# A change to a kernel

A Trainium2 kernel in Tile. Each change is traced through the code before it is run; then its result is given, and at the end why.

## The inputs

From the reference program:

~~~python
D_MODEL = 1024
BATCH = 1
SEQ = 256
DEPTH = 1
N_META = 16
EPS = 1e-6
BLOCK = 128
D_RNN = D_MODEL
RG_BLOCKS = 8
RG_BS = D_RNN // RG_BLOCKS
CONV_W = 4
RG_C = 8.0
MLA_HEADS = 16
Q_LORA = 384
KV_LORA = 256
QK_NOPE = 64
QK_ROPE = 32
V_DIM = 64
ROPE_BASE = 10000.0
PEER_HEADS = 8
PEER_NKEYS = 128
PEER_EXPERTS = PEER_NKEYS * PEER_NKEYS
PEER_QDIM = 256
PEER_TOPK = 16
IN_SIZES = (D_RNN, D_RNN, Q_LORA, KV_LORA, QK_ROPE, D_MODEL, D_MODEL)
IN_SPLITS = tuple(int(s) for s in np.cumsum(IN_SIZES)[:-1])
D_IN = int(sum(IN_SIZES))
DEPTH_2 = 2
N_A_LAYERS = DEPTH_2 // 2
N_B_LAYERS = DEPTH_2 - N_A_LAYERS
D_FF = ((8 * D_MODEL // 3) + 127) // 128 * 128
CONV_WIDTH = 31
HEAD_DIM = 128
N_HEADS = D_MODEL // HEAD_DIM
MOBA_BLOCK = 256
MOBA_TOPK = 3
Q_CHUNK = 32
RMS_EPS = 1e-6
LN_EPS = 1e-5
MACARON_WEIGHT = 0.5
NEG_INF = -1e30
_drawn_inputs = setup_inputs
def setup_inputs(seed=0):
    out = dict(first_inputs(seed))
    for name, value in second_inputs(seed + 1).items():
        if name != "x":
            out[name + "_2"] = value
    return out
def setup_inputs(seed=0):
    import zlib
    import numpy as np
    out = dict(_drawn_inputs(seed))
    spreads = {}
    factors = {'norm1_g': 3.36,
     'rg_ba': 8.0,
     'rg_bx': 6.246,
     'q_norm_g': 6.457,
     'kv_norm_g': 6.664,
     'final_g': 4.05,
     'ffn_norm_post_2': 3.606,
     'mix_norm_pre_2': 3.025,
     'mix_norm_post_2': 2.845,
     'conv_ln_b_2': 2.671,
     'kv_norm_2': 4.657,
     'norm2_g': 5.156,
     'conv_b_in_2': 4.89,
     'conv_b_dw_2': 3.556}
    for name, (base, spread) in spreads.items():
        noise = np.random.default_rng([zlib.crc32(name.encode()), seed]).standard_normal(out[name].shape)
        drawn = base * np.exp(spread * noise) if base else spread * noise
        out[name] = __import__('jax').numpy.asarray(drawn.astype(out[name].dtype))
    for name, factor in factors.items():
        out[name] = (out[name] * factor).astype(out[name].dtype)
    return out
~~~

## The kernel

This version passes the check below. Parts that the changes do not touch are left out, as marked.

~~~python
import math
from contextlib import ExitStack
import numpy as np
import concourse.bass as bass
import concourse.tile as tile
from concourse import mybir
F32 = mybir.dt.float32
F32R = mybir.dt.float32r
BF16 = mybir.dt.bfloat16
I32 = mybir.dt.int32
U32 = mybir.dt.uint32
AF = mybir.ActivationFunctionType
ALU = mybir.AluOpType
AX = mybir.AxisListType
PSUM = bass.MemoryType.PSUM
D = 1024
NM = 16
T = 256
TT = NM + T
NFF = 11
# ... lines 21 to 31 left out
ZFROM = 8
ZN = 16
NTAP = (16, 16, 16, 16)
PLAN = "w0 w1 d64 p6: w2 d32 p7:20 s1 s2 s0 s6 q7:20 d999 t5:2 s7 r5:2 w3 s3 s4 s5"
# ... lines 36 to 54 left out
def _body(nc, tc, ctx, a, out, dbg):
    def pool(stack, name, bufs=1, space=None):
        cm = tc.tile_pool(name=name, bufs=bufs) if space is None else tc.tile_pool(name=name, bufs=bufs, space=space)
# ... lines 58 to 60 left out
    def dump(name, ap):
        if dbg is not None and name in dbg:
            nc.sync.dma_start(dbg[name], ap)
    def stop(name):
        if dbg is not None and dbg.get("stop") == name:
# ... lines 66 to 70 left out
    def load_const(name, shape, src, dt=F32):
        t = gp.tile(shape, dt, name=name)
        nc.sync.dma_start(t, src)
        return t
    def x_tile():
        return gp.tile([128, D], F32, name="x", tag="x", bufs=2)
    X = [x_tile() for _ in range(2)]
# ... lines 78 to 83 stand in the diff
    small = pool(ctx, "small")
    class Stream:
        def __init__(self):
            self.pools = [(gp, 2, 3)]
            self.gate = None
            self.calls = 0
# ... lines 90 to 95 left out
        def units(self, src, alloc=None, eng=None, behind=None):
# ... lines 97 to 102 left out
            dst = raw[:, :n]
            if len(src.shape) == 3:
                dst = dst.rearrange("p (c w) -> p c w", c=src.shape[1])
            nc.sync.dma_start(dst, src)
            self.calls += 1
            if self.aside is not None:
                self.aside(self.calls)
            res = []
            h = n // 2
            for u in range(2):
                mine = alloc.pop(0) if alloc else None
                if mine is not None:
# ... lines 115 to 122 left out
                if self.gate is not None:
                    after(i, self.gate)
                self.last = (eng or nc.vector).tensor_tensor(out=lo, in0=r, in1=hi.bitcast(F32), op=ALU.subtract)
                if behind is not None:
                    after(self.last, behind)
                res.append((hi, lo))
            return res
    st = Stream()
    def after(i, j):
        tc.add_manual_dep(i.ins, j.ins.name, mybir.DependencyInfo(mybir.DependencyClass.NoSync, mybir.DependencyReason.DATA), reason="order")
    class Half:
        def __init__(self, tiles, k):
            self.tiles, self.k = tiles, k
        def __getitem__(self, idx):
            p, c, s = idx
            if isinstance(c, slice):
                b = c.start // 4
                assert (c.stop - 1) // 4 == b
# ... lines 141 to 145 left out
    def mm2(o, wp, x, c, first, last):
        v = x[0].tiles[c // 4][:, c % 4].rearrange("p k t -> p (k t)")
        if last:
            nc.tensor.matmul(o[:, 0:256], wp[1], v[:, 0:256], start=False, stop=False)
        nc.tensor.matmul(o, wp[0], v, start=first, stop=last)
        if not last:
            nc.tensor.matmul(o[:, 0:256], wp[1], v[:, 0:256], start=False, stop=False)
# ... lines 153 to 158 stand in the diff
        (wh, wl), (xh, xl) = wp, xp
        nc.tensor.matmul(o, wh, xh, start=first, stop=False)
        nc.tensor.matmul(o, wh, xl, start=False, stop=False)
        nc.tensor.matmul(o, wl, xh, start=False, stop=last)
    def split_to(hi, lo, src):
        split_to.last = nc.scalar.activation(hi, src, AF.Copy)
        nc.vector.tensor_tensor(out=lo, in0=src, in1=hi.bitcast(F32), op=ALU.subtract)
    def rstd(parts, n, wk, rows=128, mul=None, eps=EPS):
        k = len(parts)
        ss = small.tile([128, 2], F32, name="ss", tag="ss", bufs=4)
        for i, p in enumerate(parts):
            sq = wk.tile([128, D], BF16, name="sq", tag="sq", bufs=1)
            nc.scalar.activation(sq[:rows, :p.shape[-1]], p, AF.Square, accum_out=ss[:rows, i:i + 1])
        r = small.tile([128, 1], F32, name="rs", tag="rs", bufs=4)
        if k == 2:
            nc.vector.tensor_tensor(out=r[:rows], in0=ss[:rows, 0:1], in1=ss[:rows, 1:2], op=ALU.add)
# ... lines 175 to 177 left out
        m = 1.0 if mul is None else mul ** -2
        nc.vector.tensor_scalar(r[:rows], src[:rows, 0:1], m / n, m * eps, ALU.mult, ALU.add)
        r2 = small.tile([128, 1], F32, name="rr", tag="rr", bufs=6)
        nc.gpsimd.tensor_tensor(out=r2[:rows], in0=r[:rows], in1=mhalf[:rows], op=ALU.pow)
        return r2
    def gain(i, wk, n=D, src=None, bufs=2):
        g = wk.tile([128, n], F32, name="gain", tag=f"gain{n}", bufs=bufs)
        s = a["gains"][i] if src is None else src
        nc.sync.dma_start(g, s.partition_broadcast(128))
        return g
    def transposes(src, nblk, dst_fn, rows=128):
        for b in range(0, nblk, 4):
            n = min(4, nblk - b)
            p = ps("pt")
            for j in range(n):
                nc.tensor.transpose(p[:, j * rows:(j + 1) * rows], src[:rows, (b + j) * 128:(b + j + 1) * 128], ident[:rows, :rows])
            v = p[:, :n * rows].rearrange("p (b t) -> p b t", b=n)
            dst_fn(b, n, v)
    def to_pair(hi, lo, off, n):
        def fn(b, k, v):
            split_to(hi[:, b:b + k, off:off + n], lo[:, b:b + k, off:off + n], v)
# ... lines 199 to 212 stand in the diff
            p = [ps(tag) for _ in range(2)]
            for u, pair in enumerate(st.units(src)):
                wh, wl = cut(pair, 4)
                for cc in range(4):
                    c = u * 4 + cc
                    for ob in range(2):
                        s = slice(ob * 128, ob * 128 + 128)
# ... lines 220 to 223 left out
    def gemm_rows(lhs, srcs, tail=2, alloc=None, order=None, fill=None):
# ... lines 225 to 227 left out
        def go(c, pair, t, halves=(0, 1)):
            for half in halves:
                s = slice(half * 512, half * 512 + 512)
                mm3(acc[t][half], (lhs[0][:, c, t * 128:(t + 1) * 128], lhs[1][:, c, t * 128:(t + 1) * 128]),
                    (pair[0][:, s], pair[1][:, s]), c == 0, c == n - 1)
        def walk():
            if order:
                done = [pair for src in srcs for pair in src]
                yield from ((i, done[c]) for i, c in enumerate(order))
                return
            for r, src in enumerate(srcs):
                for u, pair in enumerate(src if isinstance(src, list) else st.units(src, alloc)):
                    yield 2 * r + u, pair
        for c, pair in walk():
# ... lines 242 to 244 left out
            if c >= n - tail:
                late.append((c, pair))
# ... lines 247 to 252 left out
    def xt_tile():
        return gp.tile([128, 8, 256], F32R, name="xT", tag="xT", bufs=2)
    with ExitStack() as s1:
        bp = pool(s1, "b1")
        def S(shape, dt=F32, name="S"):
            t = bp.tile([128, 2200], dt, name=name, tag="S", bufs=13)
# ... lines 259 to 263 left out
                v = v.rearrange("p (c w) -> p c w", c=shape[1])
            return v
        def tmp(name, shape, bufs=2, dt=F32):
            return bp.tile(shape, dt, name=name, tag=name, bufs=bufs)
        zero = tmp("zero", [128, 512], 1)
# ... lines 269 to 277 stand in the diff
        ident = load_const("ident", [128, 128], a["ident"])
        def S_ws():
            return S([128, 2, 1024], F32R, "wsS")
        n1 = (S([128, 8, TT], F32R, "n1h"), S([128, 8, TT], F32R, "n1l"))
        tiles = ((0, NM), (NM, 128), (NM + 128, 128))
        norm_T(X[0], g1, n1[0], n1[1], NM, bp)
        wcq = st.units(a["wcq"][0])
        nc.sync.dma_start(X[1], a["x"][128:256])
        wcq += st.units(a["wcq"][1], [S_ws] * 2)
        xm = S([128, D], F32, "xm")
        nc.sync.dma_start(xm[:NM], a["meta"])
        wckv = [u for i in range(2) for u in st.units(a["wckv"][i], [S_ws] * 2)]
        gq = gain(None, bp, 384, a["qg"], 1)
        gk = gain(None, bp, 256, a["kvg"], 1)
# ... lines 292 to 297 left out
        def latent(w, width, i, tag):
            p = ps(tag)
            s = slice(lhs_cols(i), lhs_cols(i) + 128)
# ... lines 301 to 307 left out
        norm_T(X[1], g1, n1[0], n1[1], NM + 128, bp)
        r = rstd([xm[:NM]], D, bp, NM)
# ... lines 310 to 320 left out
        def conv_step(b):
            o = xc[:, b, :]
            nc.vector.tensor_scalar(o, xp[:, b, 0:TT], pv[:, P_CW, b:b + 1], pv[:, P_CB, b:b + 1], ALU.mult, ALU.add)
            for k in range(1, 4):
                nc.vector.scalar_tensor_tensor(out=o, in0=xp[:, b, k:k + TT], scalar=pv[:, P_CW + k, b:b + 1], in1=o, op0=ALU.mult, op1=ALU.add)
            split_to(xch[:, b, :], xcl[:, b, :], o)
        def small_pair(k, n):
            t = gp.tile([128, 2048], F32R, name="lat", tag="xT", bufs=2)
# ... lines 329 to 331 left out
        def rope_rows(dst1, dst2, x1, x2, ri, n, heads, eng=None):
# ... lines 333 to 344 left out
            eng.tensor_tensor(out=dst2, in0=v[2], in1=v[0], op=ALU.add)
        krT = tmp("krT", [128, TT], 1)
        def ev_ckv(i, p):
            o, n = tiles[i]
            r = rstd([p[:n, 0:256]], 256, bp, n)
# ... lines 350 to 362 left out
        def ev_cq(i, p):
            r = rstd([p], 384, bp)
# ... lines 365 to 368 left out
        def gr(i):
            if not ggl:
                ggl.append(S([128, 8, T], F32, "gg"))
# ... lines 372 to 381 left out
        nc.vector.tensor_scalar(sden, az, 2.0, None, ALU.add)
# ... lines 383 to 454 left out
        def vals(i):
# ... lines 456 to 461 left out
            for half in range(2):
# ... lines 463 to 467 left out
                dst = vM[:, half * 512:half * 512 + 512] if i == 0 else vA[:, i - 1, half * 512:half * 512 + 512]
# ... lines 469 to 521 left out
        iota = load_const("iota", [128, 128], a["iota"])
# ... lines 523 to 529 left out
        def soft(g, t):
# ... lines 531 to 537 left out
            for j in range(4):
# ... lines 539 to 541 left out
                nc.vector.tensor_tensor_reduce(sc[:, j, :], sp[:, :nk], ms, 1.0, -3e38, ALU.add, ALU.max, mxv[:, j:j + 1])
            nc.vector.tensor_scalar(mxv, mxv, -scale, None, ALU.mult)
            for j in range(4):
                exps.append(nc.scalar.activation(sc[:, j, :], sc[:, j, :], AF.Exp, bias=mxv[:, j:j + 1], scale=scale, accum_out=rsum[:, j:j + 1]))
# ... lines 546 to 549 left out
        def weigh(g, t, sc, rsum, scm):
# ... lines 551 to 568 left out
            for h in range(4):
                for j in range(nt):
                    s = slice((4 * g + h) * 64, (4 * g + h + 1) * 64)
# ... lines 572 to 574 left out
        def sigmoids(v):
            for b in range(0, 8, 4):
                after(nc.scalar.activation(v[:, b:b + 4, :], v[:, b:b + 4, :], AF.Sigmoid), exps[-1])
# ... lines 578 to 590 left out
        for i in range(8):
# ... lines 592 to 605 left out
            if i == 0:
                after(exps[0], last_gelu)
        assert next(rsteps, 0) == 0
# ... lines 609 to 618 left out
        def ev_att(b, p):
            nc.vector.tensor_tensor(out=sga[:, b, :], in0=p, in1=sga[:, b, :], op=ALU.mult)
            nc.vector.tensor_tensor(out=sga[:, b, :], in0=sga[:, b, :], in1=sgr[:, b, :], op=ALU.add)
            split_to(mT[0][:, b, :], mT[1][:, b, :], sga[:, b, :])
        if dbg is not None:
# ... lines 624 to 626 left out
        g2 = gain(G_NORM2, bp, bufs=1)
        acc, late = gemm_rows(mT, rows_src(a["wout"], 4), 8, [None] * 3 + [S_ws] * 5)
        xT = joined(xt_tile)
        def finish(t):
            for half in range(2):
                s = slice(half * 512, half * 512 + 512)
                nc.vector.tensor_tensor(out=X[t][:, s], in0=X[t][:, s], in1=acc[t][half], op=ALU.add)
            r = rstd([X[t][:, 0:512], X[t][:, 512:]], D, bp)
            norm_T(X[t], g2, xT[0], xT[1], t * 128, bp, r=r)
        finish(0)
        st.gate = split_to.last
# ... lines 638 to 644 stand in the diff
        cp = pool(s2, "peer")
        C = cp.tile([128, 128, T], F32, name="C")
        qT = C[:, 40:56, :]
        keys = C[:, 56:58, 0:128]
        sc = [C[:, 96:112, 128:256], C[:, 80:96, 128:256]]
        nc.sync.dma_start(keys, a["keys"])
        idT = cp.tile([128, 3, 128], F32, name="idT")
        niota = cp.tile([128, 128], F32, name="niota")
        nc.vector.tensor_scalar(niota, iota, -1.0, None, ALU.mult)
        Tv = C[:, 112:120, 192:224].rearrange("p h (s k) -> p h s k", s=2)
        If = C[:, 120:128, 192:224].rearrange("p h (s k) -> p h s k", s=2)
        Iu = C[:, 120:128, 192:224].bitcast(U32).rearrange("p h (s k) -> p h s k", s=2)
        cand = C[:, 104:112, 0:NCAND]
        cidx = C[:, 104:112, 64:64 + NCAND]
        eq = C[:, 112:128, 128:128 + NCAND]
        tsv = C[:, 112:120, 224:240]
        posu = C[:, 120:128, 224:240].bitcast(U32)
        posf = C[:, 120:128, 240:256]
        wks = [cp.tile([128, 128], F32, name=f"wk{i}") for i in range(2)]
        sl = cp.tile([128, 3, 8, 16], F32, name="sl")
        sli = cp.tile([128, 2, 128], I32, name="sli")
        def bc(v, k):
            return v.unsqueeze(3).to_broadcast([128, v.shape[1], v.shape[2], k])
        def G(i):
            after(i, st.last)
        def routing(t):
            V = nc.vector
            for s in range(16):
# ... lines 673 to 675 left out
                G(V.max(Tv[:, h, k, 0:8], src))
                V.max_index(Iu[:, h, k, 0:8], Tv[:, h, k, 0:8], src)
                V.match_replace(wk1, Tv[:, h, k, 0:8], src, -3.4e38)
                yield 0.5
                G(V.max(Tv[:, h, k, 8:16], wk1))
                V.max_index(Iu[:, h, k, 8:16], Tv[:, h, k, 8:16], wk1)
                yield 0.35
            V.tensor_copy(If, Iu)
            V.tensor_scalar(If[:, :, 0, :], If[:, :, 0, :], 128.0, None, ALU.mult)
            yield 0.6
            for src, dst in ((Tv, cand), (If, cidx)):
                for i0, ni, nj, o in CAND:
                    d = dst[:, :, o:o + ni * nj].rearrange("p h (i j) -> p h i j", i=ni)
                    V.tensor_tensor(out=d, in0=bc(src[:, :, 0, i0:i0 + ni], nj),
                                    in1=src[:, :, 1, 0:nj].unsqueeze(2).to_broadcast([128, 8, ni, nj]), op=ALU.add)
                yield 1.6
            for h in range(8):
                c = cand[:, h, :]
                wk1 = wks[h % 2]
                G(V.max(tsv[:, h, 0:8], c))
# ... lines 696 to 699 left out
                yield 0.8
            V.tensor_copy(posf, posu)
            fidx = sl[:, 0]
            for h in range(8):
                G(V.tensor_tensor(out=eq, in0=posf[:, h, :].unsqueeze(2).to_broadcast([128, 16, NCAND]),
                                  in1=iota[:, :NCAND].unsqueeze(1).to_broadcast([128, 16, NCAND]), op=ALU.is_equal))
                yield 0.9
                G(V.tensor_tensor(out=eq, in0=eq, in1=cidx[:, h, :].unsqueeze(1).to_broadcast([128, 16, NCAND]), op=ALU.mult))
                V.tensor_reduce(fidx[:, h, :], eq, AX.X, ALU.add)
                yield 1.8
            f2 = fidx.rearrange("p h k -> p (h k)")
            V.tensor_copy(sli[:, 0], f2)
            V.tensor_scalar(sli[:, 1], sli[:, 0], 127, None, ALU.bitwise_and)
            V.tensor_scalar(sli[:, 0], sli[:, 0], 7, None, ALU.logical_shift_right)
            V.tensor_scalar(sl[:, 0].rearrange("p h k -> p (h k)"), sli[:, 0], -1.0, None, ALU.mult)
            V.tensor_copy(sl[:, 1].rearrange("p h k -> p (h k)"), sli[:, 1])
            yield 0.8
            e = sl[:, 2]
# ... lines 718 to 720 left out
            V.tensor_reduce(sm, e, AX.X, ALU.add)
            V.reciprocal(sm, sm)
            V.tensor_tensor(out=e, in0=e, in1=sm.unsqueeze(2).to_broadcast([128, 8, 16]), op=ALU.mult)
            yield 0.6
            p = ps("pt")
            for j in range(3):
                nc.tensor.transpose(p[:, j * 128:(j + 1) * 128], sl[:, j].rearrange("p h k -> p (h k)"), ident)
            nc.scalar.activation(idT, p[:, :384].rearrange("p (j t) -> p j t", j=3), AF.Copy)
            yield 0.1
        tok = cp.tile([128, 2], I32, name="tok")
        tokf = cp.tile([128, 1], F32, name="tokf")
        nc.gpsimd.iota(tok, [[128, 2]], base=0, channel_multiplier=1)
        nc.vector.tensor_copy(tokf, tok[:, 0:1])
        gate = cp.tile([128, 8, 16], F32, name="gate")
        slot = cp.tile([128, 8, 16], I32, name="slot")
        Tv1, If1 = (cp.tile([128, 2, 16], F32, name=n) for n in ("Tv1", "If1"))
        Iu1 = cp.tile([128, 2, 16], U32, name="Iu1")
# ... lines 738 to 743 stand in the diff
        def routing_by_head(h):
            V = nc.vector
            for k in range(2):
                src = sc[0][:, 2 * h + k, :]
                wk1 = wkh[k]
                G(V.max(Tv1[:, k, 0:8], src))
                V.max_index(Iu1[:, k, 0:8], Tv1[:, k, 0:8], src)
                V.match_replace(wk1, Tv1[:, k, 0:8], src, -3.4e38)
                yield 0.6
                G(V.max(Tv1[:, k, 8:16], wk1))
                V.max_index(Iu1[:, k, 8:16], Tv1[:, k, 8:16], wk1)
                yield 0.4
            V.tensor_scalar(If1[:, 0, :], Iu1[:, 0, :], 128.0, tokf, ALU.mult, ALU.add)
            V.tensor_scalar(If1[:, 1, :], Iu1[:, 1, :], 128.0 * 128, None, ALU.mult)
            for src, dst in ((Tv1, cand1), (If1, cidx1)):
                for i0, ni, nj, o in CAND:
                    d = dst[:, o:o + ni * nj].rearrange("p (i j) -> p i j", i=ni)
                    V.tensor_tensor(out=d, in0=src[:, 0, i0:i0 + ni].unsqueeze(2).to_broadcast([128, ni, nj]),
                                    in1=src[:, 1, 0:nj].unsqueeze(1).to_broadcast([128, ni, nj]), op=ALU.add)
                yield 0.7
            wk1 = wkh[0]
            G(V.max(tsv1[:, 0:8], cand1))
# ... lines 766 to 775 left out
            yield 0.9
            G(V.tensor_tensor(out=eqh, in0=posf1.unsqueeze(2).to_broadcast([128, 16, NCAND]),
                              in1=iota[:, :NCAND].unsqueeze(1).to_broadcast([128, 16, NCAND]), op=ALU.is_equal))
            yield 0.9
            G(V.tensor_tensor(out=eqh, in0=eqh, in1=cidx1.unsqueeze(1).to_broadcast([128, 16, NCAND]), op=ALU.mult))
            yield 0.9
            G(V.tensor_reduce(fid1, eqh, AX.X, ALU.add))
            V.tensor_copy(slot[:, h, :], fid1)
            V.reciprocal(sm, sm)
            V.tensor_scalar(e, e, sm, None, ALU.mult)
            yield 1.2
# ... lines 787 to 792 stand in the diff
            oh = x_tile().rearrange("p (q w) -> p q w", q=4)
            G(nc.vector.tensor_tensor(out=oh[:, :, 0:128], in0=iota.unsqueeze(1).to_broadcast([128, 4, 128]),
                                      in1=idT[:, 1, t0 - 128:t0 - 124].unsqueeze(2).to_broadcast([128, 4, 128]), op=ALU.is_equal))
            for k in range(4):
                t = t0 + k - 128
                o = oh[:, k, 128:256]
                if k < NACT:
                    nc.scalar.activation(o, iota, AF.Abs, bias=idT[:, 0, t:t + 1])
                    nc.scalar.activation(o, o, AF.Relu, bias=idT[:, 2, t:t + 1], scale=-4.0)
                else:
                    G(nc.vector.tensor_scalar(o, niota, idT[:, 0, t:t + 1], idT[:, 2, t:t + 1], ALU.is_equal, ALU.mult))
            p = ps("pm")
            for k in range(4):
                nc.tensor.matmul(p[:, k * 128:(k + 1) * 128], oh[:, k, 0:128], oh[:, k, 128:256], start=True, stop=True)
            v = p.rearrange("p (q a) -> p a q", q=4)
            cs = C[:, 0:bound, t0:t0 + 4]
# ... lines 809 to 814 stand in the diff
            other = routing(1)
            for h in range(8):
                yield h, 0.0
                for c in routing_by_head(h):
                    yield h, c
                if h:
                    yield 8, 0.0
                share = 0.0
                while 1 <= h < 6 and share < 12.2:
                    c = next(other, None)
                    if c is None:
                        break
                    share += c * RC
# ... lines 828 to 834 stand in the diff
        todo = work()
        spent = [0.0]
        nxt = [next(todo)]
        def advance(limit, heads=9):
            while nxt[0] is not None and nxt[0][0] < heads and spent[0] < limit:
# ... lines 840 to 854 left out
        for r in range(8):
            gemm_i([a["wpq"][r]], xT, ev_q(r), T)
            if r:
                scores(r - 1)
            if r == 1:
                for t in range(2):
                    nc.sync.dma_start(xd[:, t, :], X[t])
        for n in range(64):
            p = ps("pa")
            for u, pair in enumerate(st.units(a["peer_u"][n])):
                wh, wl = cut(pair, 8)
                for c in range(8):
                    mm3(p[:, u * 256:(u + 1) * 256], (wh[:, c, :], wl[:, c, :]), (xT[0][:, c, :], xT[1][:, c, :]), c == 0, c == 7)
# ... lines 868 to 870 left out
            cn = C[:, 2 * n:2 * n + 2, :]
            done = Scattered.done
            if done:
                hb = cp.tile([128, 2, 128], F32, name="hb", tag="hb", bufs=2)
                nc.scalar.activation(hb[:, :, :done], v[:, :, T - done:], AF.Gelu_apprx_tanh)
                nc.vector.tensor_tensor(out=cn[:, :, T - done:], in0=hb[:, :, :done], in1=cn[:, :, T - done:], op=ALU.mult)
# ... lines 877 to 883 stand in the diff
        ch = {}
        def vgo(ai, pair, t):
            c = ch[ai // 4]
            for half in range(2):
                s = slice(half * 512, half * 512 + 512)
# ... lines 889 to 900 stand in the diff
        gated_c(0)
        def coef(g):
            ch[g] = gp.tile([128, 2, 4, T], F32R, name="ch", tag="xT", bufs=2)
            split_to(ch[g][:, 0], ch[g][:, 1], C[:, 4 * g:4 * g + 4, :])
            if g + 1 < 32:
                gated_c(g + 1)
        for n in range(60):
            if n % 2 == 0:
                coef(n // 2)
            for u, pair in enumerate(st.units(pvv[n])):
# ... lines 911 to 914 left out
    with ExitStack() as s3:
        bp = pool(s3, "b2")
        st.pools.append((bp, 1, 5))
        st.reset()
        def tmp(name, shape, bufs=2, dt=F32):
            return bp.tile(shape, dt, name=name, tag=name, bufs=bufs)
        def t256(name):
            return bp.tile([128, 256], F32, name=name, tag="t256", bufs=7)
        def Q(shape, dt=F32, name="Q"):
            t = bp.tile([128, 2048], dt, name=name, tag="Q", bufs=5)
# ... lines 925 to 931 left out
        def post(t, acc, g, mul):
            r = rstd(acc, D, bp, mul=mul)
            ys = []
            for half in range(2):
                y = tmp("y", [128, 512])
                nc.vector.tensor_tensor(out=y, in0=acc[half], in1=g[:, half * 512:half * 512 + 512], op=ALU.mult)
                ys.append(y)
            for half, y in enumerate(ys):
                s = slice(half * 512, half * 512 + 512)
                nc.vector.scalar_tensor_tensor(out=X[t][:, s], in0=y, scalar=r, in1=X[t][:, s], op0=ALU.mult, op1=ALU.add)
        def run(fs):
            for f in fs or ():
                f()
                run.last = split_to.last
        def gated(src, gate=True):
            st.gate = run.last if gate and GATE else None
            u = st.units(src)
            st.gate = None
            return u
        class Pre:
# ... lines 952 to 960 stand in the diff
            nx = nxt()
            guw, dnw, hh, hT = {}, {}, {}, {}
            pd = None
            def GU(tl, f):
                p = {t: ps("pm") for t in tl}
                for c in range(8):
                    pair = cut(guw[f][c // 2], 2)
                    for t in tl:
                        ts_ = slice(t * 128, t * 128 + 128)
                        mm3(p[t], (xT[0][:, c, ts_], xT[1][:, c, ts_]), (pair[0][:, c % 2, :], pair[1][:, c % 2, :]), c == 0, c == 7)
                for t in tl:
# ... lines 972 to 978 stand in the diff
                    hT[f] = tuple(tmp(f"hT{k}", [128, 2, T], 2, F32R) for k in range(2))
                return hT[f]
            def TR(t, f):
                hp = hpair(f)
                transposes(hh[t, f], 2, to_pair(hp[0], hp[1], t * 128, 128))
            def GT(f):
                p = {(b, j): ps("pt" if j else "pm") for b in range(2) for j in range(2)}
                for c in range(8):
                    pair = cut(guw[f][c // 2], 2)
                    for j in range(2):
                        for b in range(2):
                            s = slice(j * 256 + b * 128, j * 256 + b * 128 + 128)
                            mm2(p[b, j], (pair[0][:, c % 2, s], pair[1][:, c % 2, s]), xT, c, c == 0, c == 7)
                hp = hpair(f)
                sg, h = [t256("sg") for _ in range(2)], [t256("hh") for _ in range(2)]
                for b in range(2):
                    halves(sg[b], p[b, 0])
                    nc.scalar.activation(sg[b], sg[b], AF.Silu)
                for b in range(2):
                    halves(h[b], p[b, 1])
                for b in range(2):
                    nc.vector.tensor_tensor(out=h[b], in0=h[b], in1=sg[b], op=ALU.mult)
                    split_to(hp[0][:, b, :], hp[1][:, b, :], h[b])
            def DN(t, f, hs=(0, 1)):
                hp = hT[f]
                ts_ = slice(t * 128, t * 128 + 128)
# ... lines 1005 to 1007 left out
                for b, half in order:
                    pair = dnw[f][b]
                    s = slice(half * 512, half * 512 + 512)
# ... lines 1011 to 1014 left out
            last = NFF - 1
            def load_dn(f):
                dnw[f] = st.units(w[f, 2])
            load(0)
            load(1, True)
            for t in range(2):
                for f in range(2):
                    GU((t,), f)
# ... lines 1023 to 1029 left out
            for f in range(2, last):
# ... lines 1031 to 1035 left out
            f = last
            load(f)
            load_dn(f - 1)
            GU((0,), f)
            DN(0, f - 1)
            load_dn(f)
# ... lines 1042 to 1049 stand in the diff
            run(p0)
            DN(1, f, (1,))
            post(1, pd[1], gpost, 0.5)
            return nx.xT, nx(1)
        def q_tile():
            return Q([128, 8, 256], F32R, "xT2")
        late = []
        for n in range(60, 64):
            for u, pair in enumerate(st.units(pvv[n])):
                vgo(2 * n + u, pair, 0)
                late.append((2 * n + u, pair))
        hres = Q([128, 2, D], F32, "hres")
        nc.sync.dma_start(hres, xd)
        gf = gain(G_FINAL, bp, bufs=3)
        nx = Pre([(G_FPRE, q_tile)])
        X = [x_tile() for _ in range(2)]
        def finish2(t):
            for half in range(2):
                s = slice(half * 512, half * 512 + 512)
                nc.vector.tensor_tensor(out=X[t][:, s], in0=hres[:, t, s], in1=acc[t][half], op=ALU.add)
            r = rstd([X[t]], D, bp)
            nc.vector.scalar_tensor_tensor(out=X[t], in0=X[t], scalar=r, in1=gf, op0=ALU.mult, op1=ALU.mult)
            return nx(t)
        p0 = finish2(0)
        for ai, pair in late:
            vgo(ai, pair, 1)
        run(p0)
        pend = finish2(1)
        xT, = nx.xT
        dump("b1", X[0])
        stop("b1")
        (xT,), pend = ffn(0, xT, lambda: Pre([(G_MPRE + 0, q_tile)]), pend)
        dump("f0", X[0])
# ... lines 1083 to 1085 left out
        pw = gp.tile([128, 2048], F32, name="pw", tag="xT", bufs=2).rearrange("p (k t) -> p k t", k=8)
# ... lines 1087 to 1094 left out
        def in_turn(i):
            if "pe" in turn:
                after(i, turn["pe"])
# ... lines 1098 to 1117 left out
        def taps(lane):
            bank = ps("pa")
            for j, (b, k0, k1) in enumerate(lane):
                if k0 == k1:
                    return
                dst = t256("part") if k0 else cv[:, b, :]
                parts.setdefault(b, []).append(dst)
                acc = bank[:, j % 2 * T:j % 2 * T + T]
                for k in range(k0, k1):
                    u, o, w = uslot(b)[:, k:k + T], dst if k == k1 - 1 else acc, pv[:, P_DW + k, b:b + 1]
                    if k > k0:
                        nc.vector.scalar_tensor_tensor(out=o, in0=u, scalar=w, in1=acc, op0=ALU.mult, op1=ALU.add)
                    elif k == 0:
                        nc.vector.tensor_scalar(o, u, w, pv[:, P_DB, b:b + 1], ALU.mult, ALU.add)
                    else:
                        nc.vector.tensor_scalar(o, u, w, None, ALU.mult)
                    yield
        def taps_pool(b, slot, n):
# ... lines 1136 to 1139 left out
            for k in range(2, n, 4):
                m = min(4, n - k)
                win = bass.AP(tensor=u.tensor, offset=u.offset + k, ap=[u.ap[0], [1, m], [1, T]])
                nc.gpsimd.tensor_tensor(out=pr[:, :m, :], in0=win, in1=pv[:, P_DW + k:P_DW + k + m, b:b + 1].to_broadcast([128, m, T]), op=ALU.mult)
                for i in range(0, m, 2):
                    c = min(2, m - i)
                    turn["pool"] = nc.gpsimd.tensor_tensor(out=acc[:, :c, :], in0=acc[:, :c, :], in1=pr[:, i:i + c, :], op=ALU.add)
# ... lines 1147 to 1157 left out
        def glu(b, pa, pg, o, n):
            sg = t256("sg")
# ... lines 1160 to 1165 left out
        nx = Pre([(G_FPRE + 1, q_tile)])
        rows = Q([128, 2, D], F32, "rows")
        bst = small.tile([128, 2, 4, 6], F32, name="bst")
        order = []
# ... lines 1170 to 1182 left out
        def stats(b):
# ... lines 1184 to 1198 left out
            for t in range(2):
                dst = rows[:, t, f * 128:(f + n) * 128]
# ... lines 1201 to 1300 left out
        p0 = nx(0)
# ... lines 1302 to 1305 left out
        xT, = nx.xT
        dump("conv", X[0])
        stop("conv")
        (xT,), pend = ffn(1, xT, lambda: Pre([(G_FPRE + 2, xt_tile)]), pend)
# ... lines 1310 to 1313 left out
        def G8(n):
            return gp.tile([128, 2048], F32, name="g8", tag="xT", bufs=2).rearrange("p (c w) -> p c w", c=n)
# ... lines 1316 to 1318 left out
        def ev_copy(dst, scale):
            def fn(b, p):
                nc.scalar.activation(dst[:, b, :], p, AF.Copy, scale=scale)
# ... lines 1322 to 1333 left out
        def soft2(g, t):
            nk = 128 * (t + 1)
            sc = (tmp("xn", [128, D], 1) if t else tmp("y", [128, 512]))[:, :4 * nk].rearrange("p (h k) -> p h k", h=4)
# ... lines 1337 to 1339 left out
            for j in range(4):
# ... lines 1341 to 1343 left out
                nc.vector.tensor_tensor_reduce(sc[:, j, :], sp[:, :nk], av, 1.0, -3e38, ALU.add, ALU.max, mxv[:, j:j + 1])
# ... lines 1345 to 1363 left out
        def weigh2(g, t, v, rsum):
            po = ps("pm")
            for h in range(4):
                hs = slice((4 * g + h) * 128, (4 * g + h + 1) * 128)
# ... lines 1368 to 1373 left out
        def values(t):
            acc = [ps("pa") for _ in range(2)]
            for n, src in enumerate(rows_src(a["wv"], 4)):
                for u, pair in enumerate(st.units(src)):
                    c = 2 * n + u
                    for half in range(2):
                        s = slice(half * 512, half * 512 + 512)
# ... lines 1381 to 1385 left out
        gemm_i([a["wk"][i] for i in range(4)], xkv, ev_copy(kT, 1.0), T)
# ... lines 1387 to 1407 left out
        gpost = gain(G_MPOST + 1, bp, bufs=3)
        nx = Pre([(G_FPRE + 3, q_tile)])
        post(0, acc[0], gpost, None)
        p0 = nx(0)
        late()
        run(p0)
        post(1, acc[1], gpost, None)
        pend = nx(1)
        xT, = nx.xT
        dump("attn", X[0])
# ... lines 1418 to 1424 stand in the diff
        ffn(3, xT, NoPre, pend)
def pack(i):
    g = {k: np.asarray(v) for k, v in i.items()}
    f32 = np.float32
    def cols(w, width=256):
# ... lines 1430 to 1441 left out
    wk = g["w_ukv"][0].reshape(2, 128, 16, 128)
    d["wkn"] = np.ascontiguousarray(wk[..., :64].transpose(1, 0, 2, 3)).reshape(128, -1)
    d["wkv"] = np.ascontiguousarray(wk[..., 64:].transpose(1, 0, 2, 3)).reshape(128, -1)
# ... lines 1445 to 1470 left out
    d["wk"] = cols(g["w_kv_2"][:, :1024])
# ... lines 1472 to 1475 left out
    d["iota"] = np.broadcast_to(np.arange(128, dtype=f32), (128, 128))
# ... lines 1477 to 1499 left out
~~~

## The check

Each version is built for the chip and then run in the instruction-level simulator with its race detector on. The run must end, and the outputs must be finite and agree with the reference within bounds. A version can fail by a data race, a semaphore race, a deadlock, NaN or inf, wrong values, a read of memory that it has not written, or a refusal by the build. The simulator fills memory that was never written with NaN and refuses most reads of bytes that still belong to an earlier tile. Tile gives a tile its slot at its first write; tiles of one tag take their slots in the order in which the code first writes them, while other ready work may be reordered; a deadlock over slots is found when the kernel is built.

## Change 1, to the kernel above

~~~diff
--- before.py
+++ after.py
@@ -78,6 +78,7 @@
     dp = pool(ctx, "dram", space=bass.MemoryType.DRAM)
     xd = dp.tile([128, 2, D], F32, name="xd")
     gd = dp.tile([128, 128 * 128], F32, name="gd")
+    gd4 = dp.tile([128, 128 * 128], F32, name="gd4")
     nc.sync.dma_start(X[0], a["x"][0:128])
     mhalf = gp.tile([128, 1], F32, name="mhalf")
     nc.vector.memset(mhalf, -0.5)
@@ -153,6 +154,9 @@
     def halves(out, p):
         nc.scalar.activation(out, p[:, 256:512], AF.Copy)
         return nc.vector.tensor_tensor(out=out, in0=p[:, 0:256], in1=out, op=ALU.add)
+    def wait_for(i, js):
+        for j in js:
+            tc.add_manual_dep(i.ins, j.ins.name, mybir.DependencyInfo(mybir.DependencyClass.Sync, mybir.DependencyReason.DATA), reason="same elements")
     def cut(pair, c):
         return tuple(v.rearrange("p (c w) -> p c w", c=c) for v in pair)
     def mm3(o, wp, xp, first, last):
@@ -199,14 +203,16 @@
         return fn
     def norm_T(src, g, hi, lo, off, wk, rows=128, r=None):
         norm_only(src, g, wk, rows, r, (hi, lo, off))()
-    def norm_only(src, g, wk, rows, r, dst):
+    def norm_only(src, g, wk, rows, r, dst, behind=None):
         hi, lo, off = dst
         if r is None:
             r = rstd([src], D, wk, rows)
         xn = wk.tile([128, D], F32, name="xn", tag="xn", bufs=1)
         for half in range(2):
             s = slice(half * 512, half * 512 + 512)
-            nc.vector.scalar_tensor_tensor(out=xn[:rows, s], in0=src[:, s], scalar=r[:rows], in1=g[:rows, s], op0=ALU.mult, op1=ALU.mult)
+            i = nc.vector.scalar_tensor_tensor(out=xn[:rows, s], in0=src[:, s], scalar=r[:rows], in1=g[:rows, s], op0=ALU.mult, op1=ALU.mult)
+            if behind is not None:
+                after(i, behind)
         return lambda: transposes(xn, 8, to_pair(hi, lo, off, rows), rows)
     def gemm_i(srcs, rhs, evac, n, off=0, tag="pa"):
         for r, src in enumerate(srcs):
@@ -269,9 +275,10 @@
         nc.gpsimd.memset(zero, 0.0)
         def clear(i):
             i -= ZFROM
-            if 0 <= i < ZN:
+            if 0 <= i < 3 * ZN // 2:
                 w = 128 * 128 // ZN
-                nc.sync.dma_start(gd[:, i * w:(i + 1) * w].rearrange("p (r w) -> p r w", w=512),
+                dst, i, w = (gd, i, w) if i < ZN else (gd4, i - ZN, 2 * w)
+                nc.sync.dma_start(dst[:, i * w:(i + 1) * w].rearrange("p (r w) -> p r w", w=512),
                                   zero.unsqueeze(1).to_broadcast([128, w // 512, 512]))
         st.aside = clear
         g1 = gain(G_NORM1, bp, bufs=1)
@@ -638,7 +645,7 @@
         late()
         finish(1)
         st.aside = None
-        assert st.calls >= ZFROM + ZN
+        assert st.calls >= ZFROM + 3 * ZN // 2
         dump("h1", X[0])
         stop("h1")
     with ExitStack() as s2:
@@ -738,6 +745,7 @@
         cand1, cidx1 = (cp.tile([128, NCAND], F32, name=n) for n in ("cand1", "cidx1"))
         tsv1, posf1, fid1 = (cp.tile([128, 16], F32, name=n) for n in ("tsv1", "posf1", "fid1"))
         posu1 = cp.tile([128, 16], U32, name="posu1")
+        placed = []
         gflat = gd.rearrange("p (e o) -> (p e) o", o=1)
         eqh = C[:, 112:128, 0:NCAND]
         wkh = [C[:, 100 + i, 0:128] for i in range(2)]
@@ -787,6 +795,10 @@
             for k in range(16):
                 i = nc.gpsimd.indirect_dma_start(gflat, bass.IndirectOffsetOnAxis(ap=slot[:, h, k:k + 1], axis=0), gate[:, h, k:k + 1], None,
                                                  compute_op=ALU.add)
+                if k == 0:
+                    wait_for(i, placed)
+                    placed.clear()
+                placed.append(i)
                 tc.declare_no_dep(i.ins, group="gates%d" % h, reason="other elements")
                 tc.add_to_no_dep_group("gates%d" % h, i.ins)
         def scatter(t0, bound):
@@ -809,6 +821,30 @@
             nc.vector.tensor_tensor(out=cs, in0=v[:, 0:bound, :], in1=cs, op=ALU.mult)
             if bound < 128:
                 nc.scalar.activation(C[:, bound:128, t0:t0 + 4], v[:, bound:128, :], AF.Copy)
+        quarter = cp.tile([128, 128], I32, name="quarter")
+        nc.gpsimd.iota(quarter, [[32, 4], [0, 32]], base=0, channel_multiplier=0)
+        slq = cp.tile([128, 32], I32, name="slq")
+        gaq = cp.tile([128, 32], F32, name="gaq")
+        qflat = gd4.rearrange("p (e o) -> (p e) o", o=1)
+        def by_quarters():
+            V = nc.vector
+            s0 = sl[:, 0].rearrange("p h k -> p (h k)")
+            V.tensor_scalar(s0, sli[:, 1], 128.0 * 128, tokf, ALU.mult, ALU.add)
+            V.scalar_tensor_tensor(out=s0, in0=sli[:, 0], scalar=128.0, in1=s0, op0=ALU.mult, op1=ALU.add)
+            V.tensor_tensor(out=sli[:, 0], in0=s0, in1=quarter, op=ALU.add)
+            for q in range(4):
+                s = slice(32 * q, 32 * q + 32)
+                nc.gpsimd.dma_start(slq[s], sli[0:32, 0, s])
+                nc.gpsimd.dma_start(gaq[s], sl[0:32, 2].rearrange("p h k -> p (h k)")[:, s])
+            for j in range(32):
+                i = nc.gpsimd.indirect_dma_start(qflat, bass.IndirectOffsetOnAxis(ap=slq[:, j:j + 1], axis=0), gaq[:, j:j + 1], None,
+                                                 compute_op=ALU.add)
+                if j % 16 == 0:
+                    wait_for(i, placed)
+                    placed.clear()
+                placed.append(i)
+                tc.declare_no_dep(i.ins, group="quads%d" % (j // 16), reason="other elements")
+                tc.add_to_no_dep_group("quads%d" % (j // 16), i.ins)
         class Scattered:
             done = 0
         def work():
@@ -828,7 +864,9 @@
                     yield 8, c * RC
             for c in other:
                 yield 8, c * RC
-            for k in range(32):
+            by_quarters()
+            yield 8, 0.8
+            for k in range(24):
                 scatter(T - 4 - 4 * k, work.bound)
                 Scattered.done = 4 * k + 4
                 yield 8, 1.1 + work.bound / 240
@@ -877,7 +915,7 @@
             nc.scalar.activation(cn[:, :, :T - done], v[:, :, :T - done], AF.Gelu_apprx_tanh)
             work.bound = 2 * n + 2
             advance(WQBUD * 8 + BUD * (n + 1) if n < 62 else 1e9)
-        assert Scattered.done == 128
+        assert Scattered.done == 96
         dump("idT", idT)
         acc = [[ps("pa") for _ in range(2)] for _ in range(2)]
         pvv = a["peer_v"].rearrange("(n a j) d -> n j a d", a=2, j=128)
@@ -889,12 +927,21 @@
                 ts_ = slice(t * 128, t * 128 + 128)
                 mm3(acc[t][half], (c[:, 0, ai % 4, ts_], c[:, 1, ai % 4, ts_]), (pair[0][:, s], pair[1][:, s]), ai == 0, ai == 127)
         def gates_of(g):
-            v = x_tile()[:, 0:512].rearrange("p (a t) -> p a t", a=4)
-            nc.gpsimd.dma_start(v, gd[:, 512 * g:512 * (g + 1)].rearrange("p (a t) -> p a t", a=4))
+            v = x_tile().rearrange("p (k a t) -> p k a t", k=2, a=4)
+            if g == 0:
+                wait_for(nc.gpsimd.dma_start(v[:, 0], gd[:, 0:512].rearrange("p (a t) -> p a t", a=4)), placed)
+            else:
+                nc.gpsimd.dma_start(v[:, 0], gd[:, 512 * g:512 * (g + 1)].rearrange("p (a t) -> p a t", a=4))
+            nc.gpsimd.dma_start(v[:, 1], gd4[:, 512 * g:512 * (g + 1)].rearrange("p (a t) -> p a t", a=4))
             return v
         def gated_c(g):
             c = C[:, 4 * g:4 * g + 4, 0:128]
-            G(nc.vector.tensor_tensor(out=c, in0=c, in1=gl.pop(0), op=ALU.mult))
+            v = gl.pop(0)
+            G(nc.vector.tensor_tensor(out=c, in0=c, in1=v[:, 0], op=ALU.mult))
+            w, c = v[:, 1], C[:, 4 * g:4 * g + 4, 128:160]
+            nc.gpsimd.tensor_tensor(out=w[:, :, 0:64], in0=w[:, :, 0:64], in1=w[:, :, 64:128], op=ALU.add)
+            nc.gpsimd.tensor_tensor(out=w[:, :, 0:32], in0=w[:, :, 0:32], in1=w[:, :, 32:64], op=ALU.add)
+            nc.gpsimd.tensor_tensor(out=c, in0=c, in1=w[:, :, 0:32], op=ALU.mult)
             if g + 2 < 32:
                 gl.append(gates_of(g + 2))
         gl = [gates_of(0), gates_of(1)]
@@ -952,9 +999,9 @@
             def __init__(self, items):
                 self.g = [gain(gi, bp, bufs=3) for gi, _ in items]
                 self.xT = [joined(alloc) for _, alloc in items]
-            def __call__(self, t):
+            def __call__(self, t, behind=None):
                 r = rstd([X[t]], D, bp)
-                return [norm_only(X[t], g, bp, 128, r, (x[0], x[1], t * 128)) for g, x in zip(self.g, self.xT)]
+                return [norm_only(X[t], g, bp, 128, r, (x[0], x[1], t * 128), behind) for g, x in zip(self.g, self.xT)]
         def ffn(i, xT, nxt, pend):
             w = a["ffn"][i]
             gpost = gain(G_FPOST + i, bp, bufs=3)
@@ -972,7 +1019,7 @@
                     sg = t256("sg")
                     h = t256("hh")
                     nc.scalar.activation(sg, p[t][:, 0:256], AF.Silu)
-                    nc.vector.tensor_tensor(out=h, in0=p[t][:, 256:512], in1=sg, op=ALU.mult)
+                    GU.last = nc.vector.tensor_tensor(out=h, in0=p[t][:, 256:512], in1=sg, op=ALU.mult)
                     hh[t, f] = h
             def hpair(f):
                 if f not in hT:
@@ -1042,8 +1089,8 @@
             TR(0, f)
             DN(0, f)
             post(0, pd[0], gpost, 0.5)
-            p0 = nx(0)
             GU((1,), f)
+            p0 = nx(0, GU.last)
             DN(1, f - 1)
             TR(1, f)
             DN(1, f, (0,))
@@ -1418,7 +1465,7 @@
         stop("attn")
         class NoPre:
             xT = None
-            def __call__(self, t):
+            def __call__(self, t, behind=None):
                 for half in range(2):
                     s = slice(half * 512, half * 512 + 512)
                     nc.sync.dma_start(out[t * 128:(t + 1) * 128, s], X[t][:, s])
~~~

### Trace

1. The hunks in order.
   - `gd4`: a second DRAM tile [128, 16384] F32.
   - `wait_for`: adds Sync manual dependencies.
   - `norm_only`: gains `behind`, an order edge on its two vector instructions.
   - `clear`: 24 calls instead of 16; the last 8 zero `gd4`. The assertion on `st.calls` becomes 32.
   - `placed`: a list; the first scatter of each head waits for the previous list.
   - `by_quarters`: new tiles `quarter`, `slq`, `gaq` in pool `peer`; tokens 128..159 go to `gd4` by 32 indirect DMAs.
   - `work`: 24 one-hot scatters, final `done` 96.
   - `gates_of`/`gated_c`: the whole `x` tile holds `gd` and `gd4` parts; three Pool operations fold and apply the quarters.
   - `Pre`, `GU`, `ffn`, `NoPre`: `nx(0, GU.last)` comes after `GU((1,), f)`.

2. Does `clear` cover `gd4`? `i -= ZFROM` gives 0..23, and `w` = 16384/16 = 1024. At i = 15 the right-hand tuple gives gd columns 15360..16383. At i = 16 it gives (gd4, 0, 2048), columns 0..2047; at i = 23, index 7, columns 14336..16383. The source is `zero` broadcast to [128, 4, 512], matching the destination's 4 runs of 512. All 16384 columns are zeroed by calls 8..31.

3. Are there 32 calls? Visible or derivable: `wcq` 2, `wckv` 2, four 1024-wide input projections (16), `wout` 4, and up-projections, gate blocks and output projections in left-out lines. The attention keys and values alone (256 × 2048) need about 2, queries (384 × 1536) about 3, attention output 4. That passes 32 by estimate; the exact callers are left out, so a small build risk remains.

4. Which indices does `by_quarters` form? After `routing(1)`, `sli[:, 1]` is expert mod 128 (j) and `sli[:, 0]` expert shifted by 7 (i). `s0 = j*16384 + tokf`, with `tokf` equal to the partition number, then `+ 128*i`, then `+ quarter`. For columns 0, 40, 127 `quarter` is 0, 32, 96. For rows t < 32 the maximum is below 2^21, so fp32 arithmetic is exact; the Trainium skill puts the limit at 2^24. Row t < 32 gives flat (j, 128*i + 32q + t), inside [128, 16384]. The one-hot path uses the same layout C[j, i, t].

5. Is overwriting `sl[:, 0]` premature? The transposes into `idT` precede it, since `for c in other` exhausts `routing(1)`; the write after the read is an ordinary tile dependency. `sl[:, 2]` keeps the normalised gates for the `gaq` copies.

6. Shapes of the copies: q = 0 takes `sli[0:32, 0, 0:32]` to `slq[0:32]`; q = 3 takes columns 96..127 to partitions 96..127. Both sides are [32, 32] and neither casts. All 128 rows of `slq` and `gaq` are written before the first scatter reads them.

7. Can two lanes hit one element? In DMA j, partition 32q+t holds token t, slot 32q+j. Different t or q differ in the low column part, so indices are unique in one DMA, as the Trainium skill's DMA page requires. Across DMAs 0..15 one quarter holds one head, 2q, whose 16 experts are distinct. DMAs 16..31 hold head 2q+1, which may repeat an expert.

8. Is that repeat ordered? At j = 16, `wait_for(i, placed)` waits for all sixteen of the first half by Sync edges. The no-dependency group changes from "quads0" to "quads1" there, so Tile's tracking between the halves stays, and later members follow on the same queue. The DMA page demands a completion wait before a second accumulate on the same bytes; this is that wait. Heads 0..7 on `gd` are treated likewise.

9. Do the readers wait? `placed` ends with j = 16..31. `gates_of(0)` waits for those before reading `gd`; head 7's scatters were waited for at j = 0. The `gd4` read comes next on the GpSimd queue and has its own tracked read after write. Nothing is cleared without having been waited for: each `placed.clear()` follows `wait_for`.

10. Are tokens 128..159 right in C? Scatters k = 0..23 start at 252 down to 160, and `done` ends at 96. Every n therefore writes plain GELU into columns below T - done, at least 0..159. Column 128..159 is then multiplied only in `gated_c`. Folding 64 onto 64 and 32 onto 32 sums four quarters; g = 0 handles rows 0..3, g = 31 rows 124..127. No token is gated twice.

11. Are the Pool operands legal? All lie in SBUF and are fp32, and in-place outputs match `in0` exactly. Each core reads only its own partitions, and `coef` reads C through tracked dependencies.

12. The `x` tag: `gates_of` views 2×4×128 = 1024 floats, exactly the [128, 1024] tile. `gl` holds two tiles with two slots; g+2 is requested after the reads of g are issued, so a slot comes free. One-hot tiles precede these in code order, so no wait cycle appears.

13. Space: the new tiles take 512 + 128 + 128 = 768 bytes per partition beside C's 131072. Stream buffer sizes are left out, so the total cannot be formed. Iota with a 4×32 pattern into a flat 128-wide tile matches in element count; whether the builder wants equal rank is not shown.

14. The `ffn` move: does `after(i, behind)` close a cycle? `GU.last` needs matmuls on row tile 1, weights `guw[f]` already loaded, and a `pm` bank. None needs the new norm; its transposes run later in `run(p0)`. Both ends are on VectorE and `GU.last` is issued earlier, so the edge points backwards. `sq` and `xn` keep their order. Other callers use `behind=None`, and `NoPre` accepts the argument.

15. Weighing: the riskiest access is the second accumulate pass over `gd4`, closed by `if j % 16 == 0: wait_for(i, placed)` with the quarter offset. Left are build risks: pool space, the iota pattern and the call count. The forecast is a pass.

Verdict before the run: it passes the check (chance of passing: 77 in 100).

### Result

The version failed with a data race.

~~~text
RaceCondition: Single-core race (core 0)
READ(gd4_67) without proper synchronization with prior op WRITE(gd4_67) that updates DMASW4_49 to 272, but this READ only waited on DMASW4_49 >= 256. Both are SDMA packets (numbered per (queue, engine) ring, over the whole run, in the order their producers registered them): prior is packet #132 on SWDGE queue 0 (qPoolDynamic) engine 8; current is packet #136 on SWDGE queue 0 (qPoolDynamic) engine 8: same ring (engine 8), but no packet from #132 up to (not including) #136 carries DMB, and a bit on the later packet itself orders nothing before it. Remedy: DMB on the earlier packet (or one betwee [cut]
Prior Instruction I-6870 :  PL DMACopy wait:S[DMASW4_49]>=256 out=[dt.float32@gd4_67_set:[[1, 2097152], [1, 1]]] in=[dt.float32@gaq_3178_set+13:[[32, 128], [1, 1]], dt.int32@slq_3177_set+13:[[32, 128], [1, 1]], R[Pool_last_index_6868]] queue=qPoolDynamic mode=Copy oob_is_err=True cce_op=AluOpType.add single_packet=False ant_dge_precooked=False  update:S[DMASW4_49]+=16
Current Instruction I-6885 :  PL DMACopy wait:S[DMASW0_49]>=272 out=[dt.float32@gd4_67_set:[[1, 2097152], [1, 1]]] in=[dt.float32@gaq_3178_set+18:[[32, 128], [1, 1]], dt.int32@slq_3177_set+18:[[32, 128], [1, 1]], R[Pool_last_index_6883]] queue=qPoolDynamic mode=Copy oob_is_err=True cce_op=AluOpType.add single_packet=False ant_dge_precooked=False  update:S[DMASW0_49]+=16
~~~

## Trying a fix

The current I-6885 reads `gaq` at +18, so j = 18; the prior I-6870 is j = 13. The accumulate of 18 reads `gd4` and waits only for DMASW0_49 >= 272, while 13 ends at DMASW4_49 = 272. 18 may hold the second head of a quarter and repeat 13's expert. Only j = 16 gets `wait_for(i, placed)`; 17 to 31 carry no such edge. Packets 132 and 136 and lanes 4 and 0 of eight fit the order 13, 14, 15, 17, 18: likely 16 was held back and the ready ones overtook it. The line at fault is `if j % 16 == 0:` around the wait. Each member needs its own wait, or an edge behind the member that waits. `if k == 0:` and `if g == 0:` lean on queue position likewise. The remedy text is cut.

~~~diff
--- before.py
+++ after.py
@@ -797,6 +797,7 @@
                                                  compute_op=ALU.add)
                 if k == 0:
-                    wait_for(i, placed)
+                    before = list(placed)
                     placed.clear()
+                wait_for(i, before)
                 placed.append(i)
                 tc.declare_no_dep(i.ins, group="gates%d" % h, reason="other elements")
@@ -841,6 +842,7 @@
                                                  compute_op=ALU.add)
                 if j % 16 == 0:
-                    wait_for(i, placed)
+                    before = list(placed)
                     placed.clear()
+                wait_for(i, before)
                 placed.append(i)
                 tc.declare_no_dep(i.ins, group="quads%d" % (j // 16), reason="other elements")
@@ -929,9 +931,6 @@
         def gates_of(g):
             v = x_tile().rearrange("p (k a t) -> p k a t", k=2, a=4)
-            if g == 0:
-                wait_for(nc.gpsimd.dma_start(v[:, 0], gd[:, 0:512].rearrange("p (a t) -> p a t", a=4)), placed)
-            else:
-                nc.gpsimd.dma_start(v[:, 0], gd[:, 512 * g:512 * (g + 1)].rearrange("p (a t) -> p a t", a=4))
-            nc.gpsimd.dma_start(v[:, 1], gd4[:, 512 * g:512 * (g + 1)].rearrange("p (a t) -> p a t", a=4))
+            wait_for(nc.gpsimd.dma_start(v[:, 0], gd[:, 512 * g:512 * (g + 1)].rearrange("p (a t) -> p a t", a=4)), placed)
+            wait_for(nc.gpsimd.dma_start(v[:, 1], gd4[:, 512 * g:512 * (g + 1)].rearrange("p (a t) -> p a t", a=4)), placed)
             return v
         def gated_c(g):
~~~

Every scatter of a group now has Sync edges to all sixteen of the group before it, so whichever is issued first carries the wait and overtaking is harmless. All edges point to earlier instructions and no tile is added, so a cycle is unlikely. What remains is a scatter overtaking the one that waits for the zeroing of `gd4`, or a second fault behind the first, such as a value error in the folded gates. A pass is more likely than not. Chance of passing: 80 in 100.

The patched version passed the check.

The run confirms that the reported race is gone; the patched version was not run on a chip. The patch cures the fault and keeps `gd4`. It gives up any overtaking of one group by the next. "Every scatter of a group now has Sync edges to all sixteen" is false for head 0, whose `before` is empty. The hunks in the head loop and in `gates_of` were not tested alone, so neither is proven needed.

## Why change 1 failed

The order must hold for each member, by its own wait or by an edge behind the member that waits, because Tile may move ready work past an instruction that must wait. Before the change `gd4` and its second pass did not exist, so nothing at these lines needed the order.

A chip can be harmed. Heads 2q and 2q+1 may pick one expert for one token, and the Trainium skill's DMA page says overlapping accumulates can lose an addition, even on one ring, unless a semaphore is awaited.

The trace in hindsight. Step 8 went wrong: "Tile's tracking between the halves stays, and later members follow on the same queue." It took code order for issue order, though the check's own terms say that other ready work may be reordered. No printed line ties j = 17 to j = 16, and `declare_no_dep` with the "quads1" group removes the order inside the half. Tracking across the two groups was assumed for every member; the message shows that j = 18 had no wait that covers j = 13. Step 7 had already found that the halves may repeat an expert, so each of the sixteen needed its own edge or one that kept it behind j = 16.

"Heads 0..7 on `gd` are treated likewise" spread the same error. The head loop before the change had no `wait_for` at all and passed; `routing_by_head` work lies between heads, but no printed line shows what ordered them. Step 15 then named the faulty line as the closing one. The patched version keeps the index arithmetic of steps 2, 4 and 10, which holds.

To carry over. When accumulating DMAs are declared free of dependencies within a group, check that every member, not just the first, carries a completion edge to the earlier group that may touch the same elements, or is held by an order edge behind a member of its queue that does, because Tile can issue the other members ahead of the one that waits.
